# A change to a kernel

A Trainium2 kernel in raw Bass. Each change is traced through the code before it is run; then its result is given, and at the end why.

## The inputs

From the reference program:

~~~python
D_MODEL = 1024
BATCH = 1
SEQ = 512
DEPTH = 2
CHUNK = 64
MEM_LEN = 256
Q_BLOCK = 128
RMS_EPS = 1e-6
NEG_INF = -1e30
FOX_HEAD_DIM = 64
FOX_HEADS = (D_MODEL // 2) // FOX_HEAD_DIM
DIFF_QK_DIM = 64
DIFF_V_DIM = 2 * DIFF_QK_DIM
DIFF_HEADS = (D_MODEL // 2) // DIFF_V_DIM
ATTN_IN_WIDTH = 3 * FOX_HEADS * FOX_HEAD_DIM + FOX_HEADS + DIFF_HEADS * (4 * DIFF_QK_DIM + DIFF_V_DIM)
MLSTM_HEADS = 4
MLSTM_V_DIM = D_MODEL // MLSTM_HEADS
MLSTM_QK_DIM = MLSTM_V_DIM // 2
MLSTM_CONV = 4
MLSTM_IN_WIDTH = 2 * MLSTM_HEADS * MLSTM_QK_DIM + 2 * MLSTM_HEADS * MLSTM_V_DIM + 2 * MLSTM_HEADS
XATTN_HEADS = 4
XATTN_HEAD_DIM = D_MODEL // XATTN_HEADS
D_FF = 256 * math.ceil(8 * D_MODEL / 3 / 256)
FFN_CONV = 3
N_EVEN = (DEPTH + 1) // 2
N_ODD = DEPTH // 2
DEPTH_2 = 1
A_WIDTH = D_MODEL // 2
A_HEAD = 64
A_HEADS = A_WIDTH // A_HEAD
A_DECAY_RANK = 64
A_ICLR_RANK = 64
A_GATE_RANK = 128
GN_EPS = 64e-5
B_WIDTH = D_MODEL // 2
B_BLOCKS = 8
B_BLOCK = B_WIDTH // B_BLOCKS
def setup_inputs(seed=0):
    out = dict(first_inputs(seed))
    for name, value in second_inputs(seed + 1).items():
        if name != "x":
            out[name + "_2"] = value
    return out
def setup_inputs(seed=0):
    import zlib
    import numpy as np
    out = dict(_drawn_inputs(seed))
    spreads = {}
    factors = {'xattn_norm': 8.0,
     'mem_norm': 3.641,
     'diff_lk1': 4.104,
     'diff_lq2': 4.137,
     'mlstm_b_i': 62.53,
     'mlstm_head_norm': 3.059,
     'w2_2': 2.888,
     'a0_2': 3.747,
     'lnx_g_2': 8.0,
     'lnx_b_2': 18.074,
     'b_rgate_2': 26.23,
     'b_igate_2': 6.768,
     'b_rg_2': 8.49,
     'b_re_2': 10.85,
     'g_final_2': 9.606,
     'conv_b_2': 2.695,
     'g_ffn_2': 2.857,
     'b_ada_f_2': 3.122}
    for name, (base, spread) in spreads.items():
        noise = np.random.default_rng([zlib.crc32(name.encode()), seed]).standard_normal(out[name].shape)
        drawn = base * np.exp(spread * noise) if base else spread * noise
        out[name] = __import__('jax').numpy.asarray(drawn.astype(out[name].dtype))
    for name, factor in factors.items():
        out[name] = (out[name] * factor).astype(out[name].dtype)
    return out
~~~

## The kernel

This version passes the check below. Parts that the changes do not touch are left out, as marked.

~~~python
import math
from contextlib import ExitStack
import concourse.bass as bass
import numpy as np
from concourse import mybir
ACT = mybir.ActivationFunctionType
ALU = mybir.AluOpType
AX = mybir.AxisListType
F32 = mybir.dt.float32
F32R = mybir.dt.float32r
I32 = mybir.dt.int32
P = 128
# ... lines 13 to 15 left out
TT = T // P
MEM = 256
HALF = P // 2
# ... lines 19 to 28 left out
FOX_HEADS = 8
# ... lines 30 to 35 left out
GROUPS, PER_GROUP, EXPERTS, FE = 4, 8, 32, 256
# ... lines 37 to 46 left out
class Units:
# ... lines 48 to 61 left out
    def rows(self, s, k, w, c0, c1):
# ... lines 63 to 77 left out
class Core:
    def __init__(self, nc, ctx, A, where):
# ... lines 80 to 93 left out
        self.ident = sb("ident", [P, P])
# ... lines 95 to 99 left out
        self.causal = sb("causal", [P, P])
        self.causal_T = sb("causal_T", [P, P])
        self.chunked = sb("chunked", [P, P])
# ... lines 103 to 105 left out
        self.ring = WeightRing(list(slots), list(slots_r), [ctx.enter_context(nc.semaphore(f"weights_ready{s}")) for s in range(SLOTS)])
        self.bank = [ctx.enter_context(nc.psum_tensor(f"bank{b}", [P, 512], F32)) for b in range(8)]
# ... lines 108 to 126 left out
    def col(self, name, j=0, rows=P):
        c = self.where[name] + j
        return self.vecs[0:rows, c:c + 1]
    def cols(self, name, n, rows=P):
        c = self.where[name]
        return self.vecs[0:rows, c:c + n]
    def col_at(self, name, j, rows=P):
        return self.vecs[0:rows, bass.ds(j + self.where[name], 1)]
# ... lines 135 to 148 left out
        self.g, self.gain, self.shift, self.bank = g, gain, shift, g.bank[7]
# ... lines 150 to 233 left out
def stage_setup(g, coming):
    nc = g.nc
    with ExitStack() as ctx:
# ... lines 237 to 253 left out
        def _(pool):
            for t, value in ((g.ident, 0.0), (g.mean_all, 1.0 / D), (g.mean_256, 1.0 / 256), (g.mean_128, 1.0 / 128),
                             (g.ones, 1.0), (g.head_sum, 0.0), (g.causal, 0.0), (g.causal_T, 0.0), (g.chunked, 0.0)):
# ... lines 257 to 260 left out
            nc.gpsimd.affine_select(out=g.ident[:, :], in_=g.ident[:, :], compare_op=ALU.not_equal, fill=1.0, base=0,
                                    pattern=[[-1, P]], channel_multiplier=1).then_inc(made, 1)
            nc.gpsimd.affine_select(out=g.causal[:, :], in_=g.causal[:, :], compare_op=ALU.is_ge, fill=MASKED, base=0,
# ... lines 264 to 267 left out
            nc.gpsimd.memset(g.chunked[0:HALF, HALF:P], MASKED).then_inc(made, 1)
            for h in range(2):
                pool.wait_ge(made, 16 + h)
                nc.gpsimd.memset(g.head_sum[h * HALF:(h + 1) * HALF, h * HALF:(h + 1) * HALF], 1.0).then_inc(made, 1)
# ... lines 272 to 308 left out
def stage_dense_residual(g, units, coming, src, gate=None, modulation=False):
# ... lines 310 to 312 left out
    with ExitStack() as ctx:
        sem, sb = g.stage(ctx, f"dense{units.base[0]}")
        w_rounded, s_rounded, w_split, s_split, used, done, read, passed = (
            sem(n) for n in ("w_rounded", "s_rounded", "w_split", "s_split", "used", "product_done", "bank_read", "passed"))
        w = [Split(sb(f"w_hi{b}", [P, D], F32R), sb(f"w_lo{b}", [P, D], F32R)) for b in range(2)]
        s = [Split(sb(f"s_hi{b}", [P, T], F32R), sb(f"s_lo{b}", [P, T], F32R)) for b in range(2)]
        beside = Modulation(g, ctx) if modulation else None
        block = ctx.enter_context(nc.Block())
        def steps(eng, step, cut=0):
            def alone(i):
                for b in range(2):
                    step(i, b, 2 * i + b, slice(2 * i + b, 2 * i + b + 1), i < cut or (i == cut and b == 0))
            def loop(start, end):
                with eng.Fori(start, end) as i:
                    for b in range(2):
                        step(i, b, 2 * i + b, bass.ds(2 * i + b, 1), start < cut)
            alone(0)
            if cut:
                loop(1, cut)
                alone(cut)
                loop(cut + 1, rounds - 1)
            else:
                loop(1, rounds - 1)
            alone(rounds - 1)
        @block.sync
        def _(sp):
            with sp.Fori(1, rounds) as i:
                for b in range(2):
                    sp.wait_ge(w_split, 2 * i + b - 1)
                    units.load(sp, i, b)
            sp.wait_ge(w_split, 2 * rounds)
            first_loads(sp, coming)
        @block.scalar
        def _(act):
            if beside:
                beside.scalar(act)
            def step(i, b, k, tile, early):
                if not isinstance(i, int) or i > 0:
                    act.wait_ge(used, k - 1)
                units.wait(act, i, b)
                nc.scalar.activation(w[b].hi[:, :], units.rows(b, 0, D, 0, D), ACT.Copy).then_inc(w_rounded, 1)
                nc.scalar.activation(s[b].hi[:, :], src[:, tile, :].rearrange("p a n -> p (a n)"), ACT.Copy).then_inc(s_rounded, 1)
                if beside and early:
                    beside.load(act, beside.PLACES * k + beside.PLACES)
            steps(act, step, beside.steps // 2 if beside else 0)
        @block.gpsimd
        def _(pool):
            def step(i, b, k, tile, early):
                pool.wait_ge(w_rounded, k + 1)
                pool.sem_inc(passed, 1)
                nc.gpsimd.tensor_tensor(w[b].lo[:, :], units.rows(b, 0, D, 0, D), w[b].hi[:, :], ALU.subtract).then_inc(w_split, 1)
                pool.wait_ge(s_rounded, k + 1)
                pool.sem_inc(passed, 1)
                nc.gpsimd.tensor_tensor(s[b].lo[:, :], src[:, tile, :].rearrange("p a n -> p (a n)"), s[b].hi[:, :],
                                        ALU.subtract).then_inc(s_split, 1)
            steps(pool, step)
        @block.tensor
        def _(pe):
            def step(i, b, k, tile, early):
                first = isinstance(i, int) and k == 0
                last = isinstance(i, int) and k == 2 * rounds - 1
                pe.wait_ge(w_split, k + 1)
                pe.wait_ge(s_split, k + 1)
                for m in range(KT):
                    mm = split_products(nc, g.bank[m][:, :], w[b].cut(m * P, (m + 1) * P), Split(s[b].hi[:, :], s[b].lo[:, :]), first, last)
                    if last:
                        mm.then_inc(done, 1)
                if not last:
                    mm.then_inc(used, 1)
            steps(pe, step)
            if beside:
                pe.wait_ge(read, KT)
                beside.tensor(pe)
        @block.vector
        def _(dve):
            if beside:
                beside.vector(dve)
            for m in range(KT):
                dve.wait_ge(done, m + 1)
                here = g.x[:, m, :]
                if gate is None:
                    nc.vector.tensor_tensor(here, g.bank[m][:, :], here, ALU.add).then_inc(read, 1)
                else:
# ... lines 396 to 403 stand in the diff
    units.begin()
    scale = HALF ** -0.5
    maps = 2 if fox else 1
    first = 0 if fox else FOX_PAIRS
    turned = 4 * maps
    with ExitStack() as ctx:
        sem, sb = g.stage(ctx, "fox" if fox else "diff")
        proj_done, q_ready, k_ready, vT_ready, vt_done, v_ready = (
            sem(n) for n in ("proj_done", "q_ready", "k_ready", "vT_ready", "vt_done", "v_ready"))
        logits_done, max_done, exp_done, p_ready = (sem(n) for n in ("logits_done", "max_done", "exp_done", "p_ready"))
        turned_done, turned_even, turned_odd = (sem(n) for n in ("turned_done", "turned_even", "turned_odd"))
        values_done, mixed = sem("values_done"), sem("mixed")
        step, rows_ready = sem("step"), sem("rows_ready")
        gate_done, gate_abs, gate_exp, forget_ready = (sem(n) for n in ("gate_done", "gate_abs", "gate_exp", "forget_ready"))
        head_squared, head_summed, head_std, head_rstd = (sem(n) for n in ("head_squared", "head_summed", "head_std", "head_rstd"))
        qT, kT, vT = sb("qT", [P, T]), sb("kT", [P, T]), sb("vT", [P, T])
        v = sb("v", [P, TT, P])
        probs = sb("probs", [P, 2, TT, T])
        probs_T = sb("probs_T", [P, 2, TT, T])
        neg_max, total, inv = sb("neg_max", [P, 8]), sb("total", [P, 8]), sb("inv", [P, 8])
        if fox:
            norm = Norm(g, ctx, g.cols("mix_norm0", KT), lo=xn_lo)
            forget_hi, forget_lo = sb("forget_hi", [P, KT * FOX_HEADS], F32R), sb("forget_lo", [P, KT * FOX_HEADS], F32R)
            w_forget = Split(forget_hi[:, :], forget_lo[:, :])
            forget_rounded, forget_split = sem("forget_rounded"), sem("forget_split")
            F = sb("F", [FOX_HEADS, T])
            tmp = [sb(f"gate_tmp{j}", [FOX_HEADS, T]) for j in range(5)]
            rows = sb("rows", [FOX_HEADS, 2, T])
            minus = sb("minus", [FOX_HEADS, P])
        else:
            sub_gain = sb("sub_gain", [P, 1])
        xn = split_xn(g, xn_lo)
        whole, whole_r = units.in_place(0, KT * 3 * P)
        w = Split(sb("w_hi", [P, KT * 3 * P], F32R)[:, :], whole_r)
        w_rounded, w_split, passed = sem("w_rounded"), sem("w_split"), sem("passed")
        last = units.n - 1
        block = ctx.enter_context(nc.Block())
        @block.sync
        def _(sp):
            with sp.Fori(1, units.n) as i:
                sp.wait_ge(proj_done, 3 * i)
                units.load(sp, i, 0)
            sp.wait_ge(proj_done, 3 * units.n)
            first_loads(sp, coming)
        @block.tensor
        def _(pe):
            pe.sem_inc(turned_even, 1)
            pe.sem_inc(turned_odd, 1)
            pe.sem_inc(mixed, 1)
            if fox:
                norm.tensor(pe)
                pe.wait_ge(forget_split, 1)
                for k in range(KT):
                    norm.wait_tile(pe, k)
                    mm = split_products(nc, g.bank[6][0:FOX_HEADS, :], w_forget.cut(k * FOX_HEADS, (k + 1) * FOX_HEADS), xn[k],
                                        k == 0, k == KT - 1)
                mm.then_inc(gate_done, 1)
            def project(i, before):
                pe.wait_ge(w_split, i + 1)
                for j in range(3):
                    if before:
                        pe.wait_ge(exp_done, NLOG * i - NLOG + j + 1)
                    for k in range(KT):
                        c = (k * 3 + j) * P
                        mm = split_products(nc, g.bank[3 + j][:, :], w.cut(c, c + P), xn[k], k == 0, k == KT - 1)
                    mm.then_inc(proj_done, 1)
            def step(i, later):
                pe.wait_ge(q_ready, i + 1)
                pe.wait_ge(k_ready, i + 1)
# ... lines 473 to 489 stand in the diff
                if later:
                    project(i + 1, True)
                pe.wait_ge(v_ready, i + 1)
                pe.wait_ge(mixed, i + 1)
                for m in range(maps):
                    for n, qb in enumerate((3, 2, 1, 0)):
                        pe.wait_ge(p_ready, 4 * maps * i + 4 * m + n + 1)
                        count = turned // 2 * i + (4 * m + n) // 2
                        if 4 * m + n >= 2:
                            pe.wait_ge((turned_even, turned_odd)[n % 2], count + 1)
                        for kb in range(qb + 1):
# ... lines 501 to 510 stand in the diff
                if not fox:
                    pe.wait_ge(head_squared, i + 1)
                    nc.tensor.matmul(g.bank[0][:, :], g.mean_128[:, :], g.square[:, 0, :], start=True, stop=True)\
                      .then_inc(head_summed, 1)
                    pe.wait_ge(head_std, i + 1)
            project(0, False)
            with pe.Fori(0, last) as i:
                step(i, True)
            step(last, False)
        @block.scalar
        def _(act):
            def round_weights(i):
                units.wait(act, i, 0)
                nc.scalar.activation(w.hi, whole, ACT.Copy).then_inc(w_rounded, 1)
            def read_projections(i):
                act.wait_ge(proj_done, 3 * i + 1)
                nc.scalar.activation(qT[:, :], g.bank[3][:, :], ACT.Copy, scale=scale).then_inc(q_ready, 1)
                act.wait_ge(proj_done, 3 * i + 3)
                nc.scalar.activation(vT[:, :], g.bank[5][:, :], ACT.Copy).then_inc(vT_ready, 1)
            def step(i, later):
                if later:
                    round_weights(i + 1)
                for j, (b, places) in enumerate(LOGITS.items()):
                    act.wait_ge(max_done, NLOG * i + j + 1)
                    for m, qb, c in places:
                        keys, n = (qb + 1) * P, 4 * m + qb
                        e = nc.scalar.activation(probs[:, m, qb, 0:keys], g.bank[b][:, c:c + keys], ACT.Exp,
                                                 bias=neg_max[:, n:n + 1], accum_out=total[:, n:n + 1])
                    e.then_inc(exp_done, 1)
                if later:
                    read_projections(i + 1)
                for m in range(maps):
                    for n, qb in ((0, 3), (2, 1)):
                        act.wait_ge(turned_done, turned * i + 4 * m + n + 1)
                        nc.scalar.activation(probs_T[:, m, 0:qb + 1, qb * P:(qb + 1) * P],
                                             g.bank[0][:, 0:(qb + 1) * P].rearrange("p (a b) -> p a b", b=P),
                                             ACT.Copy).then_inc(turned_even, 1)
                act.wait_ge(values_done, i + 1)
                if fox:
                    nc.scalar.activation(g.mix[:, bass.ds(i + first, 1), :], g.bank[2][:, :], ACT.Copy).then_inc(mixed, 1)
                else:
                    nc.scalar.activation(g.square[:, 0, :], g.bank[2][:, :], ACT.Square).then_inc(head_squared, 1)
                    act.wait_ge(head_summed, i + 1)
                    nc.scalar.activation(g.std[:, :], g.bank[0][:, :], ACT.Sqrt, bias=g.eps[:, 0:1]).then_inc(head_std, 1)
            if fox:
                norm.scalar_squares(act)
                nc.scalar.activation(w_forget.hi, g.cols("w_forget", KT * FOX_HEADS), ACT.Copy).then_inc(forget_rounded, 1)
            round_weights(0)
            if fox:
                norm.scalar_rest(act)
                read_projections(0)
                act.wait_ge(gate_abs, 1)
                nc.scalar.activation(tmp[1][:, :], tmp[1][:, :], ACT.Exp, scale=-1.0).then_inc(gate_exp, 1)
            if not fox:
                read_projections(0)
            with act.Fori(0, last) as i:
                step(i, True)
            step(last, False)
        @block.gpsimd
        def _(pool):
            def rest(i):
                pool.wait_ge(w_rounded, i + 1)
                pool.sem_inc(passed, 1)
                nc.gpsimd.tensor_tensor(w.lo, whole, w.hi, ALU.subtract).then_inc(w_split, 1)
            if fox:
                pool.wait_ge(forget_rounded, 1)
                nc.gpsimd.tensor_tensor(w_forget.lo, g.cols("w_forget", KT * FOX_HEADS), w_forget.hi, ALU.subtract).then_inc(forget_split, 1)
            rest(0)
            if fox:
                norm.gpsimd(pool)
            with pool.Fori(1, units.n) as i:
                rest(i)
        @block.vector
        def _(dve):
            if fox:
                norm.vector(dve)
                z, e = tmp[0], tmp[1]
                own = Own(dve, step)
                dve.wait_ge(gate_done, 1)
                own.did(nc.vector.tensor_scalar(z[:, :], g.bank[6][0:FOX_HEADS, :], g.col("fox_bf", rows=FOX_HEADS), None, ALU.add))
                own.wait()
                nc.vector.scalar_tensor_tensor(e[:, :], z[:, :], -1.0, z[:, :], ALU.mult, ALU.max).then_inc(gate_abs, 1)
                own.did(nc.vector.memset(minus[:, :], -1.0))
# ... lines 594 to 607 left out
            per = 1 if fox else 6
            def next_keys(i):
                if fox:
                    for m in range(2):
                        nc.vector.tensor_scalar(rows[:, m, :], F[:, :], g.ident[0:FOX_HEADS, bass.ds(2 * i + m, 1)],
                                                None, ALU.mult).then_inc(rows_ready, 1)
                dve.wait_ge(proj_done, 3 * i + 2)
                nc.vector.tensor_copy(kT[:, :], g.bank[4][:, :]).then_inc(k_ready, 1)
            def round_of(i, later):
                own = Own(dve, step, i, per)
                own.base = own.base + opening
                for j, (b, places) in enumerate(LOGITS.items()):
                    dve.wait_ge(logits_done, NLOG * i + j + 1)
                    for m, qb, c in places:
                        keys, n = (qb + 1) * P, 4 * m + qb
                        r = nc.vector.tensor_reduce(neg_max[:, n:n + 1], g.bank[b][:, c:c + keys], AX.X, ALU.max, negate=True)
# ... lines 624 to 626 left out
                dve.wait_ge(exp_done, NLOG * i + NLOG)
                own.did(nc.vector.reciprocal(inv[:, :], total[:, :]))
                own.wait()
                if fox:
                    for m in range(2):
                        for qb in (3, 2, 1, 0):
                            here, n = probs[:, m, qb, 0:(qb + 1) * P], 4 * m + qb
                            nc.vector.tensor_scalar(here, here, inv[:, n:n + 1], None, ALU.mult).then_inc(p_ready, 1)
                else:
                    own.did(nc.vector.tensor_scalar(inv[:, 4:8], inv[:, 4:8], g.neg_lam[:, 0:1], None, ALU.mult))
                    for qb in (3, 2, 1, 0):
                        here = probs[:, 0, qb, 0:(qb + 1) * P]
                        own.did(nc.vector.tensor_scalar(here, here, inv[:, qb:qb + 1], None, ALU.mult))
                        own.wait()
                        nc.vector.scalar_tensor_tensor(here, probs[:, 1, qb, 0:(qb + 1) * P], inv[:, 4 + qb:5 + qb], here,
# ... lines 642 to 644 left out
                for m in range(maps):
                    for n, qb in ((1, 2), (3, 0)):
                        dve.wait_ge(turned_done, turned * i + 4 * m + n + 1)
                        nc.vector.tensor_copy(probs_T[:, m, 0:qb + 1, qb * P:(qb + 1) * P],
                                              g.bank[1][:, 0:(qb + 1) * P].rearrange("p (a b) -> p a b", b=P))\
                          .then_inc(turned_odd, 1)
                if not fox:
# ... lines 652 to 660 left out
def stage_cross_attention(g, units, coming, layer):
# ... lines 662 to 666 left out
    with ExitStack() as ctx:
# ... lines 668 to 672 left out
        logits_done, max_done, exp_done, inv_ready, p_ready = (
            sem(n) for n in ("logits_done", "max_done", "exp_done", "inv_ready", "p_ready"))
# ... lines 675 to 680 left out
        qT, kT = sb("qT", [P, 2, T]), sb("kT", [P, 2, MEM])
# ... lines 682 to 700 left out
        def _(pe):
# ... lines 702 to 725 left out
            def step(i, later):
# ... lines 727 to 729 left out
                for b in range(2):
                    for j in range(2):
                        qb = 2 * b + j
                        for m in range(2):
                            mm = nc.tensor.matmul(g.bank[4 + b][:, j * MEM:(j + 1) * MEM], qT[:, m, qb * P:(qb + 1) * P],
                                                  kT[:, m, :], start=(m == 0), stop=(m == 1))
                    mm.then_inc(logits_done, 1)
# ... lines 737 to 740 left out
                for t in range(2):
                    for qb in range(TT):
                        mm = nc.tensor.transpose(g.bank[6 + t][:, qb * P:(qb + 1) * P], probs[:, qb, t * P:(t + 1) * P], g.ident[:, :])
# ... lines 744 to 758 left out
        def _(act):
# ... lines 760 to 762 left out
            def read_queries(i):
                for m in range(2):
                    act.wait_ge(proj_done, 4 * i + m + 3)
                    nc.scalar.activation(qT[:, m, :], g.bank[m][:, :], ACT.Copy, scale=scale).then_inc(q_ready, 1)
            def step(i, later):
                for b in range(2):
                    act.wait_ge(max_done, 2 * i + b + 1)
                    for j in range(2):
                        qb = 2 * b + j
                        e = nc.scalar.activation(probs[:, qb, :], g.bank[4 + b][:, j * MEM:(j + 1) * MEM], ACT.Exp,
                                                 bias=neg_max[:, qb:qb + 1], accum_out=total[:, qb:qb + 1])
                    e.then_inc(exp_done, 1)
# ... lines 775 to 808 left out
        def _(dve):
# ... lines 810 to 812 left out
            def read_keys(i):
                dve.wait_ge(proj_done, 4 * i + 1)
                nc.vector.tensor_copy(kT[:, :, :], g.bank[2][:, :].rearrange("p (a b) -> p a b", b=MEM)).then_inc(k_ready, 1)
# ... lines 816 to 818 left out
            def step(i, later):
                for b in range(2):
                    dve.wait_ge(logits_done, 2 * i + b + 1)
                    nc.vector.tensor_reduce(neg_max[:, 2 * b:2 * b + 2], g.bank[4 + b][:, :].rearrange("p (a b) -> p a b", b=MEM),
                                            AX.X, ALU.max, negate=True).then_inc(max_done, 1)
                dve.wait_ge(exp_done, 2 * i + 2)
                nc.vector.reciprocal(inv[:, :], total[:, :]).then_inc(inv_ready, 1)
                dve.wait_ge(inv_ready, i + 1)
                for qb in range(TT):
                    p = nc.vector.tensor_scalar(probs[:, qb, :], probs[:, qb, :], inv[:, qb:qb + 1], None, ALU.mult)
# ... lines 829 to 849 left out
def stage_ffn_up(g, units, coming, layer, h):
# ... lines 851 to 853 left out
    with ExitStack() as ctx:
# ... lines 855 to 888 left out
        def _(act):
            act.sem_inc(h_done, 1)
            def round_weights(i, s):
                units.wait(act, i, s)
                nc.scalar.activation(w[s].hi, units.rows(s, 0, KT * W, 0, KT * W), ACT.Copy).then_inc(w_rounded, 1)
# ... lines 894 to 912 left out
        def _(pool):
            def rest(i, s):
                pool.wait_ge(w_rounded, 2 * i + s + 1)
                pool.sem_inc(passed, 1)
                nc.gpsimd.tensor_tensor(w[s].lo, units.rows(s, 0, KT * W, 0, KT * W), w[s].hi, ALU.subtract).then_inc(w_split, 1)
# ... lines 918 to 940 left out
def stage_mlstm(g, units, coming):
    nc = g.nc
    units.begin()
    H, VD, W = ML_HEADS, 2 * P, 2 * P
    scale = P ** -0.5
    with ExitStack() as ctx:
# ... lines 947 to 959 left out
        rows = sb("rows", [H, 2, T])
# ... lines 961 to 984 left out
        def _(pe):
# ... lines 986 to 997 left out
            def head(i, first):
# ... lines 999 to 1014 left out
                if first:
                    pe.wait_ge(G_ready, 1)
                    for t in range(TT):
                        mm = nc.tensor.transpose(g.bank[4][:, t * H:(t + 1) * H], G[:, t * P:(t + 1) * P], g.ident[0:H, 0:H])
# ... lines 1019 to 1029 left out
                for kb in range(TT):
                    A, B = (g.bank[6], g.bank[7]) if kb % 2 == 0 else (g.bank[4], g.bank[5])
                    n = T - kb * P
                    if kb == 1:
                        pe.wait_ge(og_ready, 2 * i + 2)
                    if kb >= 2:
                        pe.wait_ge(p_ready, 4 * i + kb)
                    nc.tensor.matmul(A[:, 0:n], qk[:, 1, kb * P:(kb + 1) * P], qk[:, 0, kb * P:T], start=True, stop=True)
                    nc.tensor.matmul(B[:, 0:n], g.ones[0:H, :], rows[:, 0, kb * P:T], start=True, stop=False)
                    nc.tensor.matmul(B[:, 0:P], g.ident[:, :], g.causal_T[:, :], start=False, stop=True)\
                      .then_inc(scores_done, 1)
                pe.wait_ge(v_ready, 2 * i + 2)
                nc.tensor.matmul(g.bank[3][:, :], g.ones[0:H, :], rows[:, 1, :], start=True, stop=True)
                for kb in range(TT):
                    pe.wait_ge(p_ready, 4 * i + kb + 2)
                    for j in range(3):
                        left = v[:, kb, j * P:(j + 1) * P] if j < 2 else g.ones[:, :]
                        mm = nc.tensor.matmul(g.bank[j][:, kb * P:T], left, probs_T[:, kb, kb * P:T], start=(kb == 0),
                                              stop=(kb == TT - 1), skip_group_check=True)
# ... lines 1049 to 1057 left out
        def _(act):
# ... lines 1059 to 1072 left out
            def head(i, later):
# ... lines 1074 to 1084 left out
                for kb in range(TT):
                    act.wait_ge(scores_done, 4 * i + kb + 1)
                    if kb >= 2:
                        act.wait_ge(p_ready, 4 * i + kb)
                    nc.scalar.activation(wts[:, kb % 2, 0:T - kb * P], (g.bank[7] if kb % 2 == 0 else g.bank[5])[:, 0:T - kb * P],
                                         ACT.Exp, bias=Gc[:, kb, bass.ds(i, 1)]).then_inc(weights_done, 1)
# ... lines 1091 to 1119 left out
        def _(dve):
# ... lines 1121 to 1124 left out
            own.did(nc.vector.tensor_scalar(ig[:, :], g.bank[6][0:H, :], g.col("mlstm_b_i", rows=H), None, ALU.add))
            own.did(nc.vector.tensor_scalar(z, g.bank[5][0:H, :], g.col("mlstm_b_f", rows=H), None, ALU.add))
# ... lines 1127 to 1149 left out
            with dve.Fori(0, units.n) as i:
                own = Own(dve, step, i, per)
                own.base = own.base + opening
                for j, row in enumerate((top, em)):
                    nc.vector.tensor_scalar(rows[:, j, :], row[:, :], g.ident[0:H, bass.ds(i, 1)], None,
# ... lines 1155 to 1170 left out
                for kb in range(TT):
                    dve.wait_ge(weights_done, 4 * i + kb + 1)
                    n = T - kb * P
                    nc.vector.scalar_tensor_tensor(probs_T[:, kb, kb * P:T], (g.bank[6] if kb % 2 == 0 else g.bank[4])[:, 0:n],
                                                   scale, wts[:, kb % 2, 0:n], ALU.mult, ALU.mult).then_inc(p_ready, 1)
# ... lines 1176 to 1208 left out
class Modulation:
    PARTS, PLACES = 8, 4
    def __init__(self, g, ctx):
# ... lines 1212 to 1221 left out
        self.rows, self.sums = pairs(g.mix), pairs(g.xn) + pairs(more)
        self.c = sb("c", [P, KT])
    def load(self, act, n):
        for b in range(self.PLACES):
            if not isinstance(n, int) or n > 0:
                act.wait_ge(self.used, n + b - self.PLACES + 1)
            act.dma_start(self.rows[b], self.units[bass.ds(n + b, 1)].rearrange("a p n -> (a p) n")).then_inc(self.ready[b], 16)
# ... lines 1229 to 1231 left out
    def vector(self, dve):
        n, places = self.PARTS, self.PLACES
# ... lines 1234 to 1237 left out
        with dve.Fori(0, KT) as k:
            for q in range(n):
                dve.wait_ge(self.ready[q % places], 16 * (n // places) * k + 16 * (q // places) + 16)
                if q > 0:
                    dve.wait_ge(self.used, n * k + q)
                self.g.nc.vector.scalar_tensor_tensor(self.sums[q], self.rows[q % places], self.c[:, bass.ds(k, 1)], self.sums[q],
                                                      ALU.mult, ALU.add).then_inc(self.used, 1)
    def end(self, dve):
        g, own = self.g, Own(dve, self.step)
# ... lines 1247 to 1373 left out
def stage_low_rank(g, rec, units, coming):
# ... lines 1375 to 1377 left out
    RANK = (HALF, HALF, P)
    START = (0, HALF, P)
    with ExitStack() as ctx:
# ... lines 1381 to 1388 left out
        ups = [(rec.ell, m, small[0:HALF, m * P:(m + 1) * P], low[0][:, :], ACT.Sigmoid, "w0") for m in range(AT)]
        ups += [(rec.a, m, small[0:HALF, AW + m * P:AW + (m + 1) * P], low[1][:, :], ACT.Sigmoid, "a0") for m in range(AT)]
# ... lines 1391 to 1548 left out
def stage_rwkv_chunks(g, rec, rw):
# ... lines 1550 to 1555 left out
    both = [slice(h * HALF, (h + 1) * HALF) for h in range(2)]
    with ExitStack() as ctx:
        sem, sb = g.stage(ctx, "chunks")
        S = [sb(f"S{p}", [P, PAIRS, C]) for p in TWO]
        flat = lambda t: t[:, :, :].rearrange("p a n -> p (a n)")
        places = [slot[:, :] for slot in g.ring.slots] + [flat(g.memn), flat(g.square), g.std[:, :], g.rstd[:, :],
                                                          sb("own", [P, 6 * UNIT])[:, :]]
        class Chunk:
            pass
        def carve(*shape):
            n = int(np.prod(shape))
            i = next(i for i, place in enumerate(places) if place.shape[1] >= n)
            here, places[i] = places[i][:, 0:n], places[i][:, n:]
# ... lines 1569 to 1682 left out
        def _(pe):
# ... lines 1684 to 1688 left out
            with pe.Fori(0, ROUNDS) as i:
                for w in chunks:
                    pe.wait_ge(w.y_ready, i + 1)
                for p, w in enumerate(chunks):
# ... lines 1693 to 1702 left out
                    for j, src in enumerate((w.bt, w.kt)):
                        for n in range(PAIRS):
                            for h in both:
                                mm = nc.tensor.matmul(g.bank[(2, 7)[p]][h, (j * PAIRS + n) * C:(j * PAIRS + n + 1) * C], src[h, n, :],
                                                      g.ident[h, h], start=True, stop=True)
# ... lines 1708 to 1711 left out
                    product(3, lambda h, n: w.vt[h, n, :], lambda h, n: g.ident[h, h]).then_inc(w.pairs_done, 1)
# ... lines 1713 to 1761 left out
def stage_rwkv_finish(g, rec, rw, coming):
    nc = g.nc
    with ExitStack() as ctx:
# ... lines 1765 to 1773 left out
        def _(dve):
# ... lines 1775 to 1778 left out
            for m in range(AT):
                dve.wait_ge(mean_done, m + 1)
                nc.vector.scalar_tensor_tensor(rw.y[:, m, :], g.bank[m][:, :], -1.0 / HALF, rw.y[:, m, :], ALU.mult, ALU.add)\
# ... lines 1782 to 1795 left out
        def _(act):
# ... lines 1797 to 1799 left out
            for m in range(AT):
                act.wait_ge(var_done, m + 1)
                nc.scalar.activation(std[:, m, :], g.bank[m][:, :], ACT.Sqrt, scale=1.0 / HALF, bias=g.eps[:, 2:3]).then_inc(std_ready, 1)
# ... lines 1803 to 1912 left out
class Experts:
    def __init__(self, nc, ctx, ring):
        sb = lambda name, shape, dt=F32: ctx.enter_context(nc.sbuf_tensor(f"moe_{name}", shape, dt))
        dram = lambda name, rows: nc.dram_tensor(name, [rows, D], F32, kind="Internal").ap()
        self.weight = sb("weight", [P, 2, TT])
        self.pair = sb("pair", [P, MOE_TILES], I32)
# ... lines 1919 to 1921 left out
        self.rows = dram("moe_rows", T)
# ... lines 1923 to 1925 left out
        self.ring = WeightRing(ring.slots + list(slots), ring.slots_r + list(slots_r),
                               ring.ready + [ctx.enter_context(nc.semaphore(f"expert_ready{s}")) for s in range(extra)])
        self.ring.loads = ring.loads + [0] * extra
def stage_router(g, moe, units):
    nc = g.nc
    LOGITS = GROUPS + EXPERTS
    with ExitStack() as ctx:
        sem, sb = g.stage(ctx, "router")
        norm = Norm(g, ctx, g.gains[:, 1, :], g.mod[:, 24:24 + KT])
        turned, row_read, stored, logits_done, step, to_exp, exp_done = (
            sem(n) for n in ("turned", "row_read", "stored", "logits_done", "step", "to_exp", "exp_done"))
        chosen, counted, sorted_, placed, table_done = (sem(n) for n in ("chosen", "counted", "sorted", "placed", "table_done"))
        rows = g.mix[:, :, :].rearrange("p (t h) n -> p t (h n)", h=2)
        logits = sb("logits", [P, TT, LOGITS])
# ... lines 1940 to 1948 left out
        both = sb("both", [P, TT, EXPERTS])
        earlier = sb("earlier", [P, P])
# ... lines 1951 to 1961 left out
        iota = lambda n, rows=P: g.cols("iota", n, rows)
        w_router = g.cols("w_router", KT * LOGITS)
        @block.sync
        def _(sp):
            for s in range(units.per):
                units.load(sp, 0, s)
            for t in range(TT):
                sp.wait_ge(row_read, 2 * t + 2)
                sp.dma_start(moe.rows[t * P:(t + 1) * P, :], rows[:, t, :]).then_inc(stored, 16)
            sp.wait_ge(stored, 16 * TT)
        @block.tensor
        def _(pe):
            norm.tensor(pe)
            norm.wait(pe)
            for t in range(TT):
                for k in range(KT):
                    mm = nc.tensor.matmul(g.bank[0][:, t * LOGITS:(t + 1) * LOGITS], g.xn[:, k, t * P:(t + 1) * P],
                                          w_router[:, k * LOGITS:(k + 1) * LOGITS], start=(k == 0), stop=(k == KT - 1))
            mm.then_inc(logits_done, 1)
            for t in range(TT):
                for h in range(2):
# ... lines 1983 to 1985 left out
                    for j in range(TT):
                        mm = nc.tensor.matmul(g.bank[2 + n % 4][:, j * P:(j + 1) * P], g.xn[:, h * 4 + j, t * P:(t + 1) * P],
                                              g.ident[:, :], start=True, stop=True)
                    mm.then_inc(turned, 1)
# ... lines 1990 to 2004 left out
        def _(act):
            norm.scalar(act)
            for n in range(2 * TT):
                act.wait_ge(turned, n + 1)
                nc.scalar.activation(rows[:, n // 2, n % 2 * T:(n % 2 + 1) * T], g.bank[2 + n % 4][:, :], ACT.Copy).then_inc(row_read, 1)
            act.wait_ge(to_exp, 1)
            nc.scalar.activation(exps[:, :, :], exps[:, :, :], ACT.Exp).then_inc(exp_done, 1)
            act.wait_ge(to_exp, 2)
            nc.scalar.activation(second[:, :], second[:, :], ACT.Exp).then_inc(exp_done, 1)
        @block.vector
        def _(dve):
# ... lines 2016 to 2030 left out
            do(v.scalar_tensor_tensor(earlier[:, :], g.causal_T[:, :], 0.0, g.ident[:, :], ALU.is_equal, ALU.subtract))
            dve.wait_ge(logits_done, 1)
            do(v.tensor_tensor(logits[:, :, :], g.bank[0][:, 0:TT * LOGITS].rearrange("p (t n) -> p t n", n=LOGITS),
                               g.cols("b_router", LOGITS).unsqueeze(1).broadcast_to([P, TT, LOGITS]), ALU.add))
# ... lines 2035 to 2037 left out
            do(v.tensor_tensor(parts[:, :, :, :], logits[:, :, GROUPS:LOGITS].rearrange("p t (g e) -> p t g e", e=PER_GROUP),
# ... lines 2039 to 2048 left out
            dve.wait_ge(exp_done, 2)
# ... lines 2050 to 2092 left out
            do(v.tensor_copy(moe.pair[:, :], place[:, :]))
            do(v.tensor_scalar(moe.token[:, :], moe.pair[:, :], 1, None, ALU.logical_shift_right))
# ... lines 2095 to 2097 left out
class Tile:
    def __init__(self, g, ctx, moe, tag, split=False):
# ... lines 2100 to 2106 left out
        self.turned, self.turn_read_act, self.turn_read_dve = sem("turned"), sem("turn_read_act"), sem("turn_read_dve")
# ... lines 2108 to 2110 left out
        self.rows = [t.rearrange("p a n -> p (a n)") for t in (g.mix[:, 0:2, :], g.mix[:, 2:4, :], g.square[:, :, :],
                                                               sb("rows", [P, 2, T])[:, :, :])]
# ... lines 2113 to 2115 left out
        self.token, self.pair = sb("token", [P, IN_FLIGHT], I32), sb("pair", [P, 2], I32)
    def clear(self, pool):
        for rows in self.rows:
            self.g.nc.gpsimd.memset(rows, 0.0).then_inc(self.cleared, 1)
        pool.wait_ge(self.cleared, len(self.rows))
    def gather(self, pool, n, tile, b):
        nc, moe, here = self.g.nc, self.moe, slice(b, b + 1)
# ... lines 2123 to 2125 left out
        nc.gpsimd.indirect_dma_start(out=self.rows[b], out_offset=None, in_=moe.rows,
                                     in_offset=bass.IndirectOffsetOnAxis(ap=self.token[:, here], axis=0),
                                     bounds_check=T - 1, oob_is_err=False).then_inc(self.gathered[b], 16)
    def scatter(self, pool, n, tile, b):
        nc, moe, here = self.g.nc, self.moe, slice(b, b + 1)
# ... lines 2131 to 2133 left out
        nc.gpsimd.tensor_copy(self.pair[:, here], moe.pair[:, tile]).then_inc(self.pair_copied, 1)
        pool.wait_ge(self.pair_copied, n + 1)
        pool.sem_inc(self.passed, 1)
        nc.gpsimd.indirect_dma_start(out=moe.pair_rows, out_offset=bass.IndirectOffsetOnAxis(ap=self.pair[:, here], axis=0),
                                     in_=self.out[b], in_offset=None,
                                     bounds_check=2 * T - 1, oob_is_err=False).then_inc(self.scattered[b], 16)
    def turn(self, pe, n, b, uses):
# ... lines 2141 to 2146 left out
        for k in range(KT):
            mm = self.g.nc.tensor.matmul(self.g.bank[k // 4][:, k % 4 * P:(k % 4 + 1) * P], self.rows[b][:, k * P:(k + 1) * P],
                                         self.g.ident[:, :], start=True, stop=True)
            if k % 4 == 3:
                mm.then_inc(self.turned, 1)
# ... lines 2152 to 2158 left out
    def turn_back(self, pe, n):
        pe.wait_ge(self.product_done, n + 1)
        for j in range(2):
            mm = self.g.nc.tensor.matmul(self.g.bank[4][:, j * P:(j + 1) * P], self.act[:, j * P:(j + 1) * P], self.g.ident[:, :],
# ... lines 2163 to 2174 left out
    def act_turn(self, act, n):
        act.wait_ge(self.turned, 2 * n + 1)
# ... lines 2177 to 2186 left out
    def dve_turn(self, dve, n):
        dve.wait_ge(self.turned, 2 * n + 2)
# ... lines 2189 to 2197 left out
    def half(self, b, h):
        n = KT // 2 * 2 * FE
        return self.w_hi[b][:, h * n:(h + 1) * n]
    def round_weights(self, act, b, h, slot):
        self.g.nc.scalar.activation(self.half(b, h), slot[:, 0:KT // 2 * 2 * FE], ACT.Copy).then_inc(self.w_rounded, 1)
    def round_turned(self, act, n):
        for h in range(2):
            act.wait_ge(self.turned, 2 * n + h + 1)
# ... lines 2206 to 2234 left out
def stage_experts(g, moe, units):
# ... lines 2236 to 2240 left out
    with ExitStack() as ctx:
# ... lines 2242 to 2259 left out
        def _(pool):
            w.clear(pool)
            for u in range(IN_FLIGHT):
                w.gather(pool, u, slice(u, u + 1), u)
            def rest(i, u):
# ... lines 2265 to 2267 left out
                nc.gpsimd.tensor_tensor(moe.ring.slots_r[slot][:, 0:HALF_UP], moe.ring.slots[slot][:, 0:HALF_UP], w.half(u % 2, 1),
# ... lines 2269 to 2271 left out
            def step(i, u, later):
                n, b = IN_FLIGHT * i + u, u % 2
                if later >= IN_FLIGHT:
                    pool.wait_ge(w.turned, 2 * n + 2)
# ... lines 2276 to 2321 left out
        def _(dve):
            def rest(i, u):
                n, slot = IN_FLIGHT * i + u, 2 * (u % IN_FLIGHT)
                dve.wait_ge(w.w_rounded, 2 * n + 1)
                nc.vector.tensor_tensor(moe.ring.slots_r[slot][:, 0:HALF_UP], moe.ring.slots[slot][:, 0:HALF_UP], w.half(u % 2, 0),
# ... lines 2327 to 2342 left out
def stage_more_experts(g, moe, units):
# ... lines 2344 to 2346 left out
    with ExitStack() as ctx:
# ... lines 2348 to 2367 left out
        def _(pool):
            with any_more(pool):
                def tile(n):
                    after(pool, w.turned, 2 * n)
# ... lines 2372 to 2404 left out
def stage_combine(g, moe):
    nc = g.nc
    with ExitStack() as ctx:
        sem, sb = g.stage(ctx, "combine")
        loaded = [sem("loaded0"), sem("loaded1")]
        weighed, summed, turned, added = (sem(n) for n in ("weighed", "summed", "turned", "added"))
# ... lines 2411 to 2423 left out
        def _(act):
            for t in range(TT):
                act.wait_ge(loaded[t % 2], 16 * (t // 2 + 1))
                if t >= 2:
                    act.wait_ge(turned, 2 * t - 2)
                nc.scalar.activation(out[t % 2][:, :], two[t % 2][:, 0, :], ACT.Copy, scale=moe.weight[:, 0, t:t + 1]).then_inc(weighed, 1)
        @block.vector
        def _(dve):
            def add(t):
                for h in range(2):
                    dve.wait_ge(turned, 2 * t + h + 1)
# ... lines 2435 to 2447 left out
        def _(pe):
            for t in range(TT):
                pe.wait_ge(summed, t + 1)
                for h in range(2):
                    if t >= 2:
                        pe.wait_ge(added, 2 * (t - 2) + h + 1)
                    for j in range(4):
                        k = 4 * h + j
                        mm = nc.tensor.matmul(g.bank[2 * (t % 2) + h][:, j * P:(j + 1) * P], out[t % 2][:, k * P:(k + 1) * P],
                                              g.ident[:, :], start=True, stop=True)
                    mm.then_inc(turned, 1)
# ... lines 2459 to 2498 left out
def lay_out(v):
    a, table = {}, []
    v = {k: np.asarray(x) for k, x in v.items()}
# ... lines 2502 to 2529 left out
    return {k: np.ascontiguousarray(x) for k, x in a.items()}, where
# ... lines 2531 to 2541 left out
def lay_out_second(v, a, table):
# ... lines 2543 to 2562 left out
    def diagonal(blocks):
        z = np.zeros((HALF, HALF), blocks.dtype)
# ... lines 2565 to 2571 left out
def lay_out_experts(v, a, table):
# ... lines 2573 to 2581 left out
    half = lambda e, s: np.concatenate([by_partition(up[e][s * T:(s + 1) * T]), down[e][s * P:(s + 1) * P]], 1)
    a["w_experts"] = np.stack([half(e, s) for e in range(EXPERTS) for s in range(2)]).reshape(
# ... lines 2584 to 2630 left out
def kernel(**inputs):
# ... lines 2632 to 2635 left out
    A = {name: nc.dram_tensor(f"in_{name}", a.shape, mybir.dt.from_np(a.dtype), kind="ExternalInput").ap()
         for name, a in arrays.items()}
# ... lines 2638 to 2641 left out
    r = run_bass_kernel_spmd(nc, [{f"in_{name}": a for name, a in arrays.items()}], core_ids=[0])
    return np.ascontiguousarray(np.asarray(r.results[0]["out"]).transpose(2, 1, 0).reshape(1, T, D))
~~~

## The check

Each version is built for the chip and then run in the instruction-level simulator with its race detector on. The run must end, and the outputs must be finite and agree with the reference within bounds. A version can fail by a data race, a semaphore race, a deadlock, NaN or inf, wrong values, a read of memory that it has not written, or a refusal by the build. The simulator fills memory that was never written with NaN and refuses most reads of bytes that still belong to an earlier tile.

## Change 1, to the kernel above

~~~diff
--- before.py
+++ after.py
@@ -396,8 +396,9 @@
                     nc.vector.scalar_tensor_tensor(here, g.bank[m][:, :], gate[:, m:m + 1], here, ALU.mult, ALU.add).then_inc(read, 1)
             if beside:
                 beside.end(dve)
-LOGITS = {3: [(0, 3, 0)], 4: [(0, 2, 0), (0, 0, 384)], 5: [(1, 3, 0)], 6: [(1, 2, 0), (1, 0, 384)],
+LOGITS = {3: [(0, 3, 0)], 5: [(1, 3, 0)], 4: [(0, 2, 0), (0, 0, 384)], 6: [(1, 2, 0), (1, 0, 384)],
           7: [(0, 1, 0)], 1: [(1, 1, 0)]}
+LOGIT_PAIRS = ((3, 5), (4, 6), (7, 1))
 NLOG = len(LOGITS)
 def stage_attention(g, units, coming, fox, xn_lo):
     nc = g.nc
@@ -473,17 +474,22 @@
                 pe.wait_ge(vT_ready, i + 1)
                 if fox:
                     pe.wait_ge(rows_ready, 2 * i + 2)
-                for b, places in LOGITS.items():
-                    for m, qb, c in places:
-                        keys = (qb + 1) * P
-                        half = slice(m * HALF, (m + 1) * HALF)
-                        out = g.bank[b][:, c:c + keys]
-                        nc.tensor.matmul(out, qT[half, qb * P:(qb + 1) * P], kT[half, 0:keys], start=True, stop=False)
-                        if fox:
-                            nc.tensor.matmul(out, minus[:, :], rows[:, m, 0:keys], start=False, stop=False)
-                        mm = nc.tensor.matmul(g.bank[b][:, c + keys - P:c + keys], g.ident[:, :],
-                                              (g.causal if fox else g.chunked)[:, :], start=False, stop=True)
-                    mm.then_inc(logits_done, 1)
+                for pair in LOGIT_PAIRS:
+                    for n in range(len(LOGITS[pair[0]])):
+                        for b in pair:
+                            m, qb, c = LOGITS[b][n]
+                            half, keys = slice(m * HALF, (m + 1) * HALF), (qb + 1) * P
+                            nc.tensor.matmul(g.bank[b][:, c:c + keys], qT[half, qb * P:(qb + 1) * P], kT[half, 0:keys],
+                                             start=True, stop=False)
+                        for b in pair:
+                            m, qb, c = LOGITS[b][n]
+                            keys = (qb + 1) * P
+                            if fox:
+                                nc.tensor.matmul(g.bank[b][:, c:c + keys], minus[:, :], rows[:, m, 0:keys], start=False, stop=False)
+                            mm = nc.tensor.matmul(g.bank[b][:, c + keys - P:c + keys], g.ident[:, :],
+                                                  (g.causal if fox else g.chunked)[:, :], start=False, stop=True)
+                            if n == len(LOGITS[b]) - 1:
+                                mm.then_inc(logits_done, 1)
                 for t in range(TT):
                     mm = nc.tensor.transpose(g.bank[0][:, t * P:(t + 1) * P], vT[:, t * P:(t + 1) * P], g.ident[:, :])
                 mm.then_inc(vt_done, 1)
@@ -501,10 +507,11 @@
                             mm = nc.tensor.transpose(g.bank[n % 2][:, kb * P:(kb + 1) * P],
                                                      probs[:, m, qb, kb * P:(kb + 1) * P], g.ident[:, :])
                         mm.then_inc(turned_done, 1)
-                    pe.wait_ge(turned_even, turned // 2 * i + 2 * (m + 1) + 1)
-                    pe.wait_ge(turned_odd, turned // 2 * i + 2 * (m + 1) + 1)
-                    own = slice(m * HALF, (m + 1) * HALF) if fox else slice(0, P)
-                    for kb in range(TT):
+                pe.wait_ge(turned_even, turned // 2 * i + 2 * maps + 1)
+                pe.wait_ge(turned_odd, turned // 2 * i + 2 * maps + 1)
+                for kb in range(TT):
+                    for m in range(maps):
+                        own = slice(m * HALF, (m + 1) * HALF) if fox else slice(0, P)
                         mm = nc.tensor.matmul(g.bank[2][own, kb * P:T], v[:, kb, own], probs_T[:, m, kb, kb * P:T],
                                               start=(kb == 0), stop=(kb == TT - 1), skip_group_check=True)
                 mm.then_inc(values_done, 1)
~~~

### Trace

1. The diff, hunk by hunk.
- Hunk 1 reorders the dict `LOGITS` from 3,4,5,6,7,1 to 3,5,4,6,7,1 and adds `LOGIT_PAIRS`. `NLOG` stays 6.
- Hunk 2 rewrites the logits matmuls on PE: pairs of banks, with `qT`/`kT` products of both maps first, then `minus`/`rows` and the mask. It touches banks 3,5,4,6,7,1 and `logits_done`.
- Hunk 3 moves the `turned_even`/`turned_odd` waits out of the `m` loop and interleaves the maps in bank 2. It touches `probs_T`, `v` and `values_done`.

2. Does the order of `logits_done` increments match its readers? PE, i = 0: pair (3,5) has one place each, so bank 3 brings the count to 1 and bank 5 to 2. Pair (4,6) has two places each; increments come only at n = 1, giving bank 4 → 3 and bank 6 → 4. Pair (7,1) gives 7 → 5 and 1 → 6. The vector block enumerates `LOGITS.items()` and waits `NLOG * i + j + 1`, with j = 0..5 standing for banks 3,5,4,6,7,1. Each count names its own bank. In round i the counts shift by 6i and still match. Closed.

3. Are accumulation groups intact? Bank 3 gets start=True over [0:512], then `minus` (fox), then the mask on the last 128 columns. Bank 4 at n = 0 covers columns 0:384 and finishes with its mask before n = 1 starts columns 384:512. Per the Trainium skill's PSUM page, the second start clears bits over the whole bank, yet the first group has no further matmul, so its data stays. Bank 6 is the same with m = 1. Within a pair the two open groups sit in different banks. Closed.

4. Do row tiles meet in one bank? `half` for m = 1 starts at partition 64, and `minus` with K = 8 uses rows from 0. New order in fox: product bank 3, product bank 5, `minus` bank 3, `minus` bank 5. The two adjacent products on different row tiles go to different banks. Bank 5's product (row tile 64) and bank 5's `minus` (row 0) are the same-bank pair; the `minus` for bank 3 now stands between them, where formerly they were adjacent. The passing version already has this pair in bank 5, and the two are not of one tiling mode (K = 64 against K = 8). No new exposure is visible here.

5. The order of `LOGITS` also sets the meaning of `exp_done`. The scalar block does `for j, (b, places) in enumerate(LOGITS.items())`, waits `max_done`, reads `g.bank[b]` and increments once per bank. For i = 0 that gives: bank 3 → 1, bank 5 → 2, bank 4 → 3, bank 6 → 4, bank 7 → 5, bank 1 → 6. Who else waits on intermediate values? `project` does: `pe.wait_ge(exp_done, NLOG * i - NLOG + j + 1)`, and then writes `g.bank[3 + j]`.

6. Run `project(1, True)`, called from `step(0, True)`. First `w_split >= 2`, then:
- j = 0: `exp_done >= 1`, writes bank 3. The first exp is bank 3. Good.
- j = 1: `exp_done >= 2`, writes bank 4. The second exp is bank 5; bank 4's exps, `(0, 2, 0)` and `(0, 0, 384)`, raise the count to 3. The write is allowed before they have run.
- j = 2: `exp_done >= 3`, writes bank 5. Its exp was the second. Good.
In the former order, 3,4,5, each count matched bank 3 + j. The formula was not changed with the dict.

7. Can another wait order bank 4's readers before that write? Before `project`, PE waits in the step on `q_ready`, `k_ready`, `vT_ready` and `rows_ready`, all at round-0 values, which precede the logits. `w_split >= 2` needs `w_rounded >= 2`, which comes from `round_weights(i + 1)` at the head of the scalar step, before any exp. The vt transposes after the logits carry only `vt_done`, and `v_ready`, `mixed` and `p_ready` are waited after `project`. The diff hunk and the lines after it are contiguous, so no hidden wait stands between. Nothing orders it.

8. The vector reader too: `tensor_reduce` on bank 4 is gated by `logits_done >= 3`, and bank 4's maximum lifts `max_done` only later than the two that `exp_done >= 2` implies. So the reduce of bank 4 is also unordered with PE's start=True matmul. The same holds for every i from 0 to last - 1: for i = 1 the wait is 8, while bank 4's exps reach 9. Only the last step, with later False, is clean. Bank 3's projection takes a long run of matmuls, so the reads may well finish first in time, but that is elapsed time and not an order. The PSUM page says that semaphores must guard a bank across engines and that simultaneous access is a `PSUM_COLLISION`.

9. Next-round logits: they write banks 3,5,4 after `q_ready`, `k_ready` and `vT_ready`, which cover the reads of projections 3, 4 and 5. Banks 6, 7 and 1 are covered by `p_ready`, which follows `exp_done >= NLOG * i + NLOG`. Closed.

10. Hunk 3, fox, i = 0: `turned` = 8 and the final waits are 0 + 4 + 1 = 5 on each semaphore. The initial increment plus (two per map × two maps) gives 5. For the other branch: `turned` = 4, wait 3, available 1 + 2 = 3. For i = 1 in fox it is 9 on each. The m = 1 transposes still wait through `4 * m + n >= 2`: for n = 0, count = 2 and the wait is 3, meaning both m = 0 reads of that bank are done. No cycle appears, since neither scalar nor vector waits for values before both maps are turned.

11. Bank 2 interleaved: m = 0 writes partitions 0:64 and m = 1 writes 64:128. The zero region is per bank and quadrant, so starts at kb = 0 do not clear each other. kb = 1..3 accumulate on their own quadrants. `values_done` sits on the last matmul, and PE matmuls complete in order. Both parts of `probs_T` are ready by the wait in step 10. Closed.

12. Weighing: the sole fault is the `exp_done` count in `project`, now off by one for bank 4. It is present on every schedule as missing order, in rounds where `later` holds. Wrong values would need the overwrite really to overtake the reads, which is less sure. The forecast is that the race detector reports PE's write of bank 4 against the reduce or exp that reads it.

Verdict before the run: it fails with a data race (chance of passing: 4 in 100).

### Result

The version failed with a data race.

~~~text
PsumBankConflict: PSUM bank conflict (core 0): PE WRITE(bank4) and the earlier DVE READ(bank4) both use PSUM bank 4, partitions 0-31, and nothing orders them: the earlier instruction is DVE instruction #51 and engine PE is only synchronized with DVE instructions through #49.
Prior Instruction I-849 : DVE TensorReduce out=[dt.float32@fox_neg_max_set:[[8, 128], [1, 1]]] in=[dt.float32@bank4_set+384:[[512, 128], [1, 128]]] op=AluOpType.max axis=AxisListType.X negate=True  update:S[max_done]++1
Current Instruction I-391 :  PE Matmult wait:S[exp_done]>=R[PE_tmp_388] out=[dt.float32@bank4_set:[[512, 128], [1, 512]]] in=[dt.float32r@xn_r_set:[[4096, 128], [1, 512]], dt.float32r@fox_w_hi_set+128:[[3072, 128], [1, 128]]] start_tensor_calc=True stop_tensor_calc=False tile_size=(128, 128) tile_position=(0, 0) 
~~~

## Trying a fix

Steps 6 to 8 found this: DVE instruction #51 is the `tensor_reduce` of `bank4_set+384`, PE's start=True write is `project` at j = 1, and the wait on `exp_done` orders PE only through #49. The wait must count the position of bank 3 + j in `LOGITS`.

~~~diff
--- before.py
+++ after.py
@@ -464,5 +464,5 @@
                 for j in range(3):
                     if before:
-                        pe.wait_ge(exp_done, NLOG * i - NLOG + j + 1)
+                        pe.wait_ge(exp_done, NLOG * i - NLOG + list(LOGITS).index(3 + j) + 1)
                     for k in range(KT):
                         c = (k * 3 + j) * P
~~~

In round 0 the three waits become 1, 3 and 2, so bank 4 is written only after its two exps, and these follow its reduces through `max_done`. Bank 5's wait of 2 is already met. All six exps depend only on logits issued before `project`, so no cycle arises. The remaining risk is the bank 2 interleaving, which the first fault may have hidden; its two maps use separate quadrants. Chance of passing: 92 in 100.

The patched version passed the check.

The run confirms that the computed waits close the race and that no second fault stops the check; the patched version was not run on a chip. The patch cures the fault and keeps all three hunks. Bank 4's projection now waits for a third count of `exp_done`, and bank 5's stands behind it. Swapping the bank numbers 4 and 5 in `LOGITS` and `LOGIT_PAIRS`, so that each takes over the other's list of places and its position, would be another place to mend (not run). No run tested the bank 2 interleaving alone.

## Why change 1 failed

A wait on an intermediate count of `exp_done` covers only the banks whose exps come first in the enumeration of `LOGITS`. Before the change the order 3, 4, 5 made position and bank agree, so j + 1 was right in `project`.

The missing wait comes from the code. The Trainium skill's PSUM page says that two engines on one bank and quadrant at once raise `PSUM_COLLISION`, so the hazard is real; whether it strikes depends on timing, as bank 3's projection runs in between (not run).

The trace in hindsight. The forecast before the first run was right: steps 5 to 8 decided it, and they hold.

Step 4 leaves the mask matmuls out of its order, "product bank 3, product bank 5, `minus` bank 3, `minus` bank 5": bank 3's mask matmul also stands before bank 5's `minus`, which does not change the step's conclusion. Step 9 falls short in "Banks 6, 7 and 1 are covered by `p_ready`": bank 1 is later filled by transposes and read by the vector copy, and the `turned_odd` wait, 5 for i = 0 in fox, covers that read.

Step 8 rested in part on left-out lines 624 to 626, where the `max_done` increment stands; the message then showed it on the reduce. The waits and the exp counts of steps 5 to 7 are all printed. The patched version passed, so the reordered logits and the interleaved values needed no further wait for the check.

To carry over. When a change reorders a table whose enumeration gives semaphore counts their meaning, recompute every wait on an intermediate count, especially one that derives the bank by arithmetic instead of from the table.
